# A change to a kernel

A Trainium2 kernel in raw Bass. Each change is traced through the code before it is run; then its result is given, and at the end why.

## The inputs

From the reference program:

~~~python
D_MODEL = 1024
BATCH = 1
SEQ = 512
DEPTH = 1
DEC_BATCH = 8
DEC_SEQ = 1
PAST_LEN = 4096
PAGE_SIZE = 128
A_WIDTH = D_MODEL
A_GROUPS = 8
A_GROUP_DIM = A_WIDTH // A_GROUPS
A_CHUNK = 128
B_DK = 128
B_DV = 128
B_HEADS = D_MODEL // B_DV
B_QK = B_HEADS * B_DK
B_V = B_HEADS * B_DV
C_QKV = 2 * B_QK + B_V
B_CONV = 4
B_CHUNK = 64
N_MEM = 256
M_HEADS = 4
M_HEAD_DIM = D_MODEL // M_HEADS
M_Q = M_HEADS * M_HEAD_DIM
N_GROUPS = 4
EXP_PER_GROUP = 8
N_EXPERTS = N_GROUPS * EXP_PER_GROUP
TOP_K = 2
D_EXPERT = 512
EPS = 1e-6
PROJ_SIZES = (A_WIDTH, A_WIDTH, C_QKV, B_V, B_HEADS, B_HEADS, M_Q, 3 * D_MODEL)
PROJ_WIDTH = 2 * A_WIDTH + C_QKV + B_V + 2 * B_HEADS + M_Q + 3 * D_MODEL
kernel_name = 'hybrid_gmlp_gdn_memxattn_hiermoe_step'
F32 = jnp.float32
~~~

The reference program's inputs, by name, type and shape:

~~~text
x_prompt: float32 [1, 512, 1024]
x_sample: float32 [8, 1, 1024]
mem_prompt: float32 [1, 256, 1024]
cache_mem_k: float32 [1, 8, 256, 4, 256]
cache_mem_v: float32 [1, 8, 256, 4, 256]
state_gdn: float32 [1, 8, 8, 128, 128]
state_conv: float32 [1, 8, 3, 3072]
norm_mix: float32 [1, 1024]
w_in: float32 [1, 1024, 10256]
b_gate: float32 [1, 3072]
w_s: float32 [1, 8, 128, 128]
b_s: float32 [1, 8, 128]
norm_a_v: float32 [1, 1024]
w_conv: float32 [1, 4, 3072]
a_log: float32 [1, 8]
dt_bias: float32 [1, 8]
norm_gdn_out: float32 [1, 128]
norm_mem: float32 [1, 1024]
w_mem_kv: float32 [1, 1024, 2048]
w_o: float32 [1, 1024, 1024]
norm_ffn: float32 [1, 1024]
w_router_group: float32 [1, 1024, 4]
b_router_group: float32 [1, 4]
w_router_expert: float32 [1, 1024, 32]
b_router_expert: float32 [1, 32]
w_exp_gate: float32 [1, 4, 8, 1024, 512]
w_exp_up: float32 [1, 4, 8, 1024, 512]
w_exp_down: float32 [1, 4, 8, 512, 1024]
norm_final: float32 [1024]
~~~

## The kernel

This version passes the check below. Parts that the changes do not touch are left out, as marked.

~~~python
from contextlib import ExitStack
import numpy as np
import concourse.bass as bass
from concourse import mybir
F32 = mybir.dt.float32
F32R = mybir.dt.float32r
BF16 = mybir.dt.bfloat16
I32 = mybir.dt.int32
ALU = mybir.AluOpType
ACT = mybir.ActivationFunctionType
AX = mybir.AxisListType
D = 1024
SEQ = 512
NS = 8
T = SEQ + NS
HALF = T // 2
KD = D // 128
NM = 256
NH = 8
MH = 4
CH = 128
NCH = SEQ // CH
BLK = 256
NG, EPG = 4, 8
NE = NG * EPG
DE = 512
CAP = 64
TT, NT = 104, 5
EPS = 1e-6
NPAIR = NE // 2
SC = 2 * KD
BLOCKS = [("av", 4), ("au", 4), ("mk", 4), ("mv", 4), ("ga", 4), ("qm", 4), ("gb", 4), ("z", 4),
          ("gc", 4), ("qkv", 12), ("wo", 4)]
BLOCK_KIND = [name for name, n in BLOCKS for _ in range(n)]
FIRST_BLOCK = {name: BLOCK_KIND.index(name) for name, _ in BLOCKS}
NBLK = len(BLOCK_KIND)
WO_BLOCK = FIRST_BLOCK["wo"]
WO_TILE = 2 * WO_BLOCK
QKV_TILE = 2 * FIRST_BLOCK["qkv"]
CONST = {}
# ... lines 41 to 47 stand in the diff
NCONST = _at
PARAM = {}
# ... lines 50 to 56 left out
def make_constants():
    c = np.zeros((128, NCONST), np.float32)
    p, f = np.arange(128)[:, None], np.arange(128)[None, :]
    def put(name, value):
        a, b = CONST[name]
        c[:, a:b] = value
# ... lines 63 to 69 left out
    put("merge", np.concatenate([below(s) for s in (2, 4, 8, 16, 32, 64)], axis=1))
    put("slots", np.arange(CAP))
    put("rounds", CAP * np.arange(1, 9))
# ... lines 73 to 78 stand in the diff
    return c
def make_schedule():
    after = {}
    def put(j, *events):
        after.setdefault(j, []).extend(events)
# ... lines 84 to 136 left out
def build_step(nc, a, o):
    ctx = ExitStack()
    with ctx:
        def sem(name):
            return ctx.enter_context(nc.semaphore(name))
# ... lines 142 to 151 left out
        def place(name, shape, region, off=0, dt=F32):
            return nc.alloc_sbuf_tensor_at(name, shape, dt, offset=base + 4 * (words[region] + off))
        def fixed(name, shape, dt=F32):
# ... lines 155 to 160 left out
        consts = fixed("consts", [128, NCONST])
        params = fixed("params", [128, NPARAM])
        rstd = fixed("rstd", [128, T])
# ... lines 164 to 180 left out
        n_rounds = fixed("n_rounds", [1, 8], I32)
        def const(name, rows=128):
            x, y = CONST[name]
            return consts[0:rows, x:y]
        def param(name, i=None, n=1):
            x, y = PARAM[name]
            return params[:, x:y] if i is None else params[:, x + i:x + i + n]
# ... lines 188 to 208 left out
        x1 = place("x1", [128, KD, T], "M")
# ... lines 210 to 212 left out
        h2 = place("h2", [128, KD, T], "ZG")
        ht_h = place("ht_h", [128, KD, T], "HT", 0, F32R)
# ... lines 215 to 225 stand in the diff
        xpad = [place(f"xpad{i}", [128, 528], "CQ", i * 528) for i in range(2)]
        cacc = [place(f"cacc{i}", [128, T], "CQ", 1056 + i * T) for i in range(2)]
        cvs = place("cvs", [128, 24, 4, NS], "CQ", 2112)
        cvs_sum = place("cvs_sum", [128, 24, NS], "CQ", 2880)
        s_rows = place("s_rows", [128, 2, 1024], "CQ", 0)
        s_kq = place("s_kq", [128, NS, 32], "MKV", 3336)
        s_sv = place("s_sv", [128, 2, NH, NS], "CQ", 2048)
# ... lines 233 to 238 stand in the diff
        ext = place("ext", [128, 24, 4, NS], "MKV", 1024)
        convp = place("convp", [128, 24, 3], "MKV", 1792)
# ... lines 241 to 250 left out
        k_tok = place("k_tok", [NS, NH, 128], "RAW")
        u_tok = place("u_tok", [NS, NH, 128], "RAW", 1024)
        u_diag = [place(f"u_diag{i}", [NS, NS, 128], "RAW", 2048 + 1024 * i) for i in range(2)]
# ... lines 254 to 260 stand in the diff
        moe_at = [0]
        def moe_buf(name, shape, dt=F32):
            t = place(name, shape, "MKV", 864 + moe_at[0], dt)
            moe_at[0] += (int(np.prod(shape[1:])) // (2 if dt == BF16 else 1) + 7) // 8 * 8
            assert moe_at[0] <= 4096 - 864
            return t
# ... lines 267 to 271 left out
        oh2 = moe_buf("oh2", [TT, NT, EPG])
        w8 = moe_buf("w8", [TT, NT, EPG])
        prod32 = moe_buf("prod32", [TT, NT, NG, EPG])
        comb = moe_buf("comb", [TT, NT, NE])
# ... lines 276 to 282 stand in the diff
        zoff = [0]
        def moe_z(name, shape, dt=F32):
            t = place(name, shape, "ZG", zoff[0], dt)
# ... lines 286 to 302 stand in the diff
                for h in range(2)]
        const_in = sem("const_in")
# ... lines 305 to 308 left out
        tile_mm = sem("tile_mm")
        psum_free = [sem(f"psum_free{i}") for i in range(3)]
        tile_act = sem("tile_act")
        sq_ready, rstd_ready = sem("sq_ready"), sem("rstd_ready")
# ... lines 313 to 321 left out
        out_mem, out_av, out_conv, out_st, out_y = (sem(n) for n in
# ... lines 323 to 337 left out
        delta_act = [sem(f"delta_act{i}") for i in range(2)]
        st_zero = sem("st_zero")
# ... lines 340 to 360 stand in the diff
        act_chain = sem("act_chain")
        block = ctx.enter_context(nc.Block())
# ... lines 363 to 373 left out
        def _(sp):
# ... lines 375 to 379 left out
            def load_kv(n):
                if n >= 4:
                    sp.wait_ge(kv_used, n - 3)
                src = a["cache_k"][n] if n < NS else a["cache_v"][n - NS]
                sp.dma_start(kv_ring[:, n % 4, :], src).then_inc(kv_loaded[n % 4], 16)
            def pair(w, e, n):
                return a[w][bass.ds(e, n)].rearrange("o p (k n) -> p o k n", o=n, n=DE if w != "w_down" else D)
            def load_pair(e, used=None):
                if used is not None:
                    sp.wait_ge(gate_mm, used)
# ... lines 390 to 410 left out
            for ev in SCHEDULE:
# ... lines 412 to 443 left out
                elif ev[0] == "conv_s":
# ... lines 445 to 448 left out
                    sp.wait_ge(tile_mm, WO_TILE)
# ... lines 450 to 474 left out
            sp.wait_ge(rounds_set, 1)
            rounds = sp.value_load(n_rounds[0:1, 0:1], min_val=1, max_val=9)
            with sp.If(rounds > 1):
# ... lines 478 to 487 stand in the diff
            sp.wait_ge(out_conv, 32)
            sp.wait_ge(out_s0, 16)
        @block.tensor
        def _(pe):
            mm = nc.tensor.matmul
# ... lines 493 to 496 left out
            def sum_rows(out, src, ready, base_count, n, start=0):
                for k in range(KD):
                    pe.wait_ge(ready, base_count + k + 1)
                    for hf in range(2):
                        w = n // 2
                        last = mm(out[:, hf, 0:w], const("ones"), src[:, k, hf * w:(hf + 1) * w],
                                  start=(k == 0), stop=(k == KD - 1))
                return last
            def tile(j):
# ... lines 506 to 529 left out
                cs = slice(i * 128, (i + 1) * 128)
# ... lines 531 to 551 left out
            def delta(c):
# ... lines 553 to 573 left out
                        last = nc.tensor.transpose(out[:, u, :], src(4 * hh + u, u), const("ident"))
# ... lines 575 to 660 left out
                                lambda h, u: dl[hh][10][:, u, :])
                each("wk", wk)
# ... lines 663 to 732 stand in the diff
                    cs = slice(hf * 512, (hf + 1) * 512)
                    for f in range(DE // 128):
                        last = two(pp[2][:, hf, :], act_t[:, f, :], e_down[0][:, f, cs], e_down[1][:, f, cs],
                                   f == 0, f == DE // 128 - 1)
                    last.then_inc(y_mm, 1)
            pe.wait_ge(const_in, 32)
            for ev in SCHEDULE:
# ... lines 740 to 742 left out
                elif e == "x_sumsq":
                    begin(ev)
                    sum_rows(side, x_sq, sq_ready, 0, T).then_inc(side_mm, 1)
                elif e == "m_sumsq":
                    begin(ev)
                    sum_rows(side, mem_sq, sq_ready, 8, NM).then_inc(side_mm, 1)
                elif e == "a_sumsq":
                    begin(ev)
                    sum_rows(side, a_sq, a_sq_ready, 0, T).then_inc(side_mm, 1)
# ... lines 752 to 903 left out
                elif e in ("sd_ktok", "sd_utok"):
# ... lines 905 to 907 left out
                    for h in range(NH):
                        src = s_u[:, h, :] if e == "sd_utok" else qkv[:, NH + h, SEQ:T]
# ... lines 910 to 946 left out
                elif e == "f_sum":
# ... lines 948 to 953 left out
                    if k == KD - 1:
                        last.then_inc(fin_mm, 1)
                elif e == "router":
                    pe.wait_ge(wr_split, 1)
                    pe.wait_ge(h_lo, 32)
                    narrow(pp[0][0:NG + NE], w_r_h, w_r_l, hr_h, hr_l).then_inc(router_mm, 1)
                    pe.wait_ge(lg_t_ready, 1)
                    for t in range(NT):
                        last = nc.tensor.transpose(pp[0][0:TT, 0, t * (NG + NE):(t + 1) * (NG + NE)],
                                                   lg_t[:, t * TT:(t + 1) * TT],
                                                   const("ident", NG + NE)[:, 0:NG + NE])
                    last.then_inc(logits_mm, 1)
# ... lines 966 to 972 stand in the diff
                            last = nc.tensor.transpose(
                                pp[1 + t % 3][0:TT, k // 4, (k % 4) * 128:(k % 4 + 1) * 128],
                                h2[:, k, t * TT:(t + 1) * TT], const("ident"))
                        last.then_inc(ht_mm, 1)
                elif e == "rank":
# ... lines 978 to 983 left out
                    for s in range(NT):
                        last = mm(pp[0][:, 1, 160:160 + NE], ones_b[:], hit[:, s, :],
# ... lines 986 to 1003 stand in the diff
            chain = [0]
            def link(ins):
                chain[0] += 1
                ins.then_inc(act_chain, 1)
                act.wait_ge(act_chain, chain[0])
            def split_hi(b):
                act.wait_ge(raw_loaded[b % 2], 16 * (b // 2 + 1))
                if b >= 2:
                    act.wait_ge(tile_mm, 2 * (b - 1))
                fn(w_h[b % 2][:], raw[b % 2][:], ACT.Copy).then_inc(hi_ready, 1)
            def squares(dst, src, done):
                for k in range(KD):
                    fn(dst[:, k, :], src[:, k, :], ACT.Square).then_inc(done, 1)
            def root_mean(ps, n, w):
                dst = rstd[:, 0:w].rearrange("p (a n) -> p a n", a=2)
                link(fn(dst, ps[:, :, 0:w // 2], ACT.Ln, bias=const("eps"), scale=1.0 / n))
                return fn(rstd[:, 0:w], rstd[:, 0:w], ACT.Exp, scale=-0.5)
            def tile(j):
# ... lines 1022 to 1028 left out
                if what in ("av", "au"):
                    act.wait_ge(tile_mm, j + 1)
                    dst = av if what == "av" else au
                    fn(whole(dst[:, t, :]), ps, ACT.Gelu_apprx_tanh).then_inc(psum_free[j % 3], 1)
                elif what in ("ga", "gc"):
                    act.wait_ge(tile_mm, j + 1)
# ... lines 1035 to 1059 left out
            for ev in SCHEDULE:
# ... lines 1061 to 1161 left out
                elif e == "delta":
# ... lines 1163 to 1171 left out
                    for hh in range(2):
                        wp(hh, "turn_k")
                        for step, w_, dst in (("kb", dec_kb, 5), ("kd", dec_kd, 6)):
                            for u in range(4):
                                last = fn(dl[hh][dst][:, u, :], bank[hh][0][:, u, :], ACT.Copy,
                                          scale=w_[:, c, 4 * hh + u:4 * hh + u + 1])
                            last.then_inc(delta_act[hh], 1)
                        wp(hh, "turn_v")
                        for u in range(4):
                            last = fn(dl[hh][7][:, u, :], bank[hh][1][:, u, :], ACT.Copy,
                                      scale=beta[:, c, 4 * hh + u:4 * hh + u + 1])
# ... lines 1183 to 1192 left out
                elif e == "o_sum":
# ... lines 1194 to 1203 left out
                    link(fn(orn[:].rearrange("p (a n) -> p a n", a=2), pp[0][0:16, :, 0:HALF], ACT.Ln,
                            bias=const("eps", 16), scale=1.0 / 128))
                    fn(orn[:], orn[:], ACT.Exp, scale=-0.5).then_inc(on_rows, 1)
# ... lines 1207 to 1210 left out
                elif e == "m_split":
                    for k in range(KD):
                        act.wait_ge(on_done, k + 1)
                        fn(ht_h[:, k, :], mrg[:, k, :], ACT.Copy).then_inc(h_hi, 1)
                    act.wait_ge(wr_loaded, 16)
                    fn(w_r_h[:], w_r[:], ACT.Copy).then_inc(wr_hi, 1)
                elif e == "f_sum":
                    k = ev[1]
                    act.wait_ge(x1_ready, k + 1)
                    fn(h2[:, k, :], x1[:, k, :], ACT.Square).then_inc(sq_ready, 1)
                elif e == "f_sumsq":
                    nc.scalar.preload_act_table_set("natural_log_exp_and_others")
                    act.wait_ge(fin_mm, 1)
                    root_mean(pp[3], D, T).then_inc(rstd_ready, 1)
                    for k in range(KD):
                        act.wait_ge(h_norm, 16 + k + 1)
                        fn(hr_h[:, k, :], h2[:, k, :], ACT.Copy).then_inc(h_hi, 1)
                elif e == "router":
                    act.wait_ge(router_mm, 1)
                    fn(lg_t[:].rearrange("p (a n) -> p a n", a=2), pp[0][0:NG + NE, :, 0:HALF], ACT.Copy)\
                        .then_inc(lg_t_ready, 1)
                    act.wait_ge(lg_ready, 1)
# ... lines 1233 to 1254 stand in the diff
                            for j in range(2):
# ... lines 1256 to 1280 stand in the diff
            pool.wait_ge(const_in, 32)
            for ev in SCHEDULE:
                e = ev[0]
                if e == "tile":
# ... lines 1285 to 1290 left out
                    elif what == "gc":
                        out_of_psum(pool, j)
                        tt(mrg[:, t, :], mrg[:, t, :], qc[:, t, :], ALU.add).then_inc(gc_added, 1)
# ... lines 1294 to 1309 left out
                elif e == "x_sumsq":
                    pool.wait_ge(ws_loaded, 32)
                    tt(ws_t[:], ws_t[:], const("triu").rearrange("p (o n) -> p o n", o=1)
                       .to_broadcast([128, NH, CH]), ALU.mult).then_inc(ws_masked, 1)
                elif e == "ba":
                    pool.wait_ge(wba_hi, 1)
                    tt(w_ba_l[:], w_ba[:], w_ba_h[:].bitcast(F32), ALU.subtract).then_inc(wba_split, 1)
                elif e == "sd_outer":
# ... lines 1318 to 1320 left out
                    tt(s0[:, h, :, :], s0[:, h, :, :], s_bc[:, 1, :, h:h + 1].to_broadcast([128, NS, 128]),
                       ALU.mult).then_inc(sd_dec, 1)
# ... lines 1323 to 1328 stand in the diff
            ts_ = nc.vector.tensor_scalar
            stt = nc.vector.scalar_tensor_tensor
            copy = nc.vector.tensor_copy
            chain = [0]
            def link(ins):
                chain[0] += 1
                ins.then_inc(dve_chain, 1)
                dve.wait_ge(dve_chain, chain[0])
            def weights_lo(b):
                dve.wait_ge(hi_ready, b + 1)
                tt(w_l[b % 2][:], raw[b % 2][:], w_h[b % 2][:].bitcast(F32), ALU.subtract).then_inc(lo_ready, 1)
            def normed(dst, src, gain, n, done):
                for k in range(KD):
                    stt(dst[:, k, :], src[:, k, :], param(gain, k), rstd[:, 0:n], ALU.mult, ALU.mult)\
                        .then_inc(done, 1)
# ... lines 1344 to 1352 left out
            def split_lo(lo, hi, src, at):
                for k in range(KD):
                    dve.wait_ge(h_hi, at + k + 1)
                    tt(lo[:, k, :], src[:, k, :], hi[:, k, :].bitcast(F32), ALU.subtract).then_inc(h_lo, 1)
# ... lines 1357 to 1399 left out
            for ev in SCHEDULE:
# ... lines 1401 to 1665 left out
                elif e == "router":
# ... lines 1667 to 1693 left out
                    tt(r8[:, :, 4:8, 1], gl, wide(g_top, 4), ALU.subtract).then_inc(lg_ready, 1)
# ... lines 1695 to 1705 left out
                    o4 = one4.rearrange("p t (g o) -> p t g o", o=1).to_broadcast([TT, NT, NG, EPG])
                    def over_groups(x):
                        return x[:].rearrange("p t (o x) -> p t o x", o=1).to_broadcast([TT, NT, NG, EPG])
# ... lines 1709 to 1727 stand in the diff
                             hit[:], ALU.add, ALU.mult))
                    link(ts_(rank[:, :, 0:NE], rank[:, :, 0:NE], -1.0, None, ALU.add))
                    link(ts_(rank[:, :, NE:NE + 2], rank[:, :, 0:2], -float(CAP), None, ALU.add))
                    link(nc.vector.tensor_reduce(cnt[:, 0:1], pp[0][:, 1, 160:160 + NE], AX.X, ALU.max))
# ... lines 1732 to 1796 stand in the diff
    from concourse.bass_utils import run_bass_kernel_spmd as _run
# ... lines 1798 to 1806 left out
    part = {n: w_in[:, edge[i]:edge[i + 1]] for i, n in
# ... lines 1808 to 1820 left out
        axis=1)
    def rows(w, n):
        return w.reshape(NE, n, 128, -1).transpose(0, 2, 1, 3).reshape(NE, 128, -1)
# ... lines 1824 to 1858 left out
~~~

## The check

Each version is built for the chip and then run in the instruction-level simulator with its race detector on. The run must end, and the outputs must be finite and agree with the reference within bounds. A version can fail by a data race, a semaphore race, a deadlock, NaN or inf, wrong values, a read of memory that it has not written, or a refusal by the build. The simulator fills memory that was never written with NaN and refuses most reads of bytes that still belong to an earlier tile.

## Change 1, to the kernel above

~~~diff
--- before.py
+++ after.py
@@ -41,7 +41,7 @@
 _at = 0
 for _n, _w in [("ident", 128), ("ones", 128), ("triu", 128), ("strict", 128), ("first_t", 128),
                ("merge", 6 * 128), ("slots", CAP), ("rounds", 8), ("desc4", 4), ("desc8", 8),
-               ("eps", 1),
+               ("eps", 1), ("tok_hi", NT), ("tok_lo", NT),
                ("pick", 31), ("q_scale", 1), ("q_scale_all", 1)]:
     CONST[_n] = (_at, _at + _w)
     _at += _w
@@ -73,6 +73,9 @@
     put("desc4", np.arange(4, 0, -1))
     put("desc8", np.arange(8, 0, -1))
     put("eps", EPS)
+    tok = np.arange(128)[:, None] + TT * np.arange(NT)[None, :] + 1
+    put("tok_hi", tok // 256 * 256)
+    put("tok_lo", tok % 256)
     put("pick", np.arange(31) == 15)
     put("q_scale", np.where(p < NH, -0.5 * np.log(128.0), 0.0))
     put("q_scale_all", -0.5 * np.log(128.0))
@@ -215,11 +218,9 @@
         ht_l = place("ht_l", [128, KD, T], "HT", 8 * T, F32R)
         dl = [[place(f"dl{h}_{n}", [128, 4, 128], "HT", (11 * h + n) * 512) for n in range(11)]
               for h in range(2)]
-        h2p = [place(f"h2p{i}", [TT, NT, D], "HT", i * NT * D // 2, BF16) for i in range(3)]
-        h2r = [place(f"h2r{i}", [TT, D], "HT", 3 * NT * D // 2 + i * D) for i in range(2)]
-        lg_t = place("lg_t", [NG + NE, T], "HT", 3 * NT * D // 2 + 2 * D)
-        y_hi = place("y_hi", [128, D], "HT", 3 * NT * D // 2 + 2 * D, F32R)
-        y_lo = place("y_lo", [128, D], "HT", 3 * NT * D // 2 + 3 * D, F32R)
+        h2_tok = place("h2_tok", [TT, NT, D], "HT")
+        xg = [place(f"xg{i}", [128, D], "HT", NT * D + i * D) for i in range(2)]
+        lg_t = place("lg_t", [NG + NE, T], "HT", NT * D + 2 * D)
         mem = place("mem", [128, KD, NM], "CQ")
         mem_sq = place("mem_sq", [128, KD, NM], "CQ", 2048)
         qc = place("qc", [128, KD, T], "CQ")
@@ -233,6 +234,7 @@
         l2sq = [place(f"l2sq{i}", [128, SEQ], "CQ", 3072 + i * SEQ) for i in range(2)]
         osq = [place(f"osq{i}", [128, T], "HT", (8 + i) * T) for i in range(4)]
         x_res = place("x_res", [128, KD, T], "CQ")
+        y_sb = [place(f"y_sb{i}", [128, D], "CQ", i * D) for i in range(2)]
         mk = place("mk", [128, KD, NM], "MKV")
         mv = place("mv", [128, 2, D], "MKV", 2048)
         st = place("st", [128, NH, 128], "MKV")
@@ -254,7 +256,8 @@
         s0 = place("s0", [128, NH, NS, 128], "SPL")
         hr_h = place("hr_h", [128, KD, T], "RAW", 0, F32R)
         hr_l = place("hr_l", [128, KD, T], "RAW", KD * T, F32R)
-        fsq = place("fsq", [128, KD, T], "RA")
+        fsq = [place(f"fsq{i}", [128, KD, TT], "RAW", KD * TT * i) for i in range(2)]
+        yt = place("yt", [TT, NT, 2, D], "RA")
         e_gate = place("e_gate", [128, 2, KD, DE], "RA")
         e_up = place("e_up", [128, 2, KD, DE], "RAW")
         e_down = [place("e_down0", [128, DE // 128, D], "RA", 8192), place("e_down1", [128, DE // 128, D], "RAW", 8192)]
@@ -276,7 +279,7 @@
         strict_b = moe_buf("strict_b", [TT, TT], BF16)
         ones_b = moe_buf("ones_b", [TT, 128], BF16)
         hit = moe_buf("hit", [TT, NT, NE], BF16)
-        comb3 = moe_buf("comb3", [TT, NT, NE, 3], BF16)
+        vals = moe_buf("vals", [TT, NT, NE + 2, 6], BF16)
         comb_r = moe_buf("comb_r", [TT, NT, NE])
         rank = moe_buf("rank", [TT, NT, NE + 2])
         cnt = moe_buf("cnt", [128, NE + 16])
@@ -286,17 +289,19 @@
             zoff[0] += (int(np.prod(shape[1:])) // (2 if dt == BF16 else 1) + 7) // 8 * 8
             assert zoff[0] <= 8 * T, name
             return t
-        sel = [moe_z(f"sel{i}", [TT, NT, 2, CAP], BF16) for i in range(2)]
+        sel = moe_z("sel", [TT, NT, 2, CAP], BF16)
         xt = moe_z("xt", [128, KD, 128])
         sg = moe_z("sg", [128, DE])
         act_r = moe_z("act_r", [128, DE])
         act_t = moe_z("act_t", [128, DE // 128, 128])
-        slot_w = moe_z("slot_w", [128, 8])
-        pair_w = moe_z("pair_w", [TT, NT, 2, 3], BF16)
-        ident_b = moe_z("ident_b", [128, 128], BF16)
-        sel_t = [moe_z("sel_t0", [128, T], F32R),
-                 place("sel_t1", [128, T], "HT", 3 * NT * D // 2 + 4 * D, F32R)]
-        fill = moe_z("fill", [1, 8])
+        slot_w = [moe_z(f"slot_w{i}", [128, 1]) for i in range(2)]
+        slot_v = moe_z("slot_v", [128, 6])
+        slot_n = moe_z("slot_n", [128, 4])
+        rows_of = [moe_z(f"rows_of{i}", [128, 2], I32) for i in range(2)]
+        pair_v = moe_z("pair_v", [TT, NT, 2, 6], BF16)
+        fill = moe_z("fill", [128, 16])
+        h2_rows = nc.dram_tensor("h2_rows", (T, D), F32).ap()
+        y_rows = nc.dram_tensor("y_rows", (2 * T, D), F32).ap()
         pp = [ctx.enter_context(nc.psum_tensor(f"pp{i}", [128, 2, 512], F32)) for i in range(4)]
         side = pp[3]
         bank = [[pp[2 * h + i // 2][:, i % 2, :].rearrange("p (u n) -> p u n", u=4) for i in range(4)]
@@ -340,21 +345,23 @@
         xres_loaded, wr_loaded, wr_hi, wr_split = (sem(n) for n in
                                                    ("xres_loaded", "wr_loaded", "wr_hi", "wr_split"))
         x1_ready = sem("x1_ready")
-        router_mm, ht_mm, ht_hi, ht_lo = sem("router_mm"), sem("ht_mm"), sem("ht_hi"), sem("ht_lo")
+        router_mm, ht_mm, ht_out, h2_stored = sem("router_mm"), sem("ht_mm"), sem("ht_out"), sem("h2_stored")
         lg_ready, lg_exp, hit_ready, rank_mm, rounds_set = (sem(n) for n in (
             "lg_ready", "lg_exp", "hit_ready", "rank_mm", "rounds_set"))
         eg_loaded, eu_loaded = sem("eg_loaded"), sem("eu_loaded")
         ed_loaded = [sem(f"ed_loaded{i}") for i in range(2)]
-        sc_free = sem("sc_free")
-        sel_ready, pair_w_ready, gather_mm, xt_ready = (sem(n) for n in ("sel_ready", "pair_w_ready",
-                                                                         "gather_mm", "xt_ready"))
-        slot_w_ready, y_hi_ready = sem("slot_w_ready"), sem("y_hi_ready")
+        sel_ready, rows_mm, rows_ready = sem("sel_ready"), sem("rows_mm"), sem("rows_ready")
+        xg_loaded = [sem(f"xg_loaded{i}") for i in range(2)]
+        xt_mm, xt_ready = sem("xt_mm"), sem("xt_ready")
         gate_mm, gu_mm, silu_done, act_ready = (sem(n) for n in ("gate_mm", "up_mm", "silu_done", "act_ready"))
-        at_mm, at_out, y_mm, y_out = (sem(n) for n in ("act_turned_mm", "act_turned_out", "y_mm", "y_out"))
-        selt_mm, selt_out, sc_mm = (sem(n) for n in ("sel_turned_mm", "sel_turned_out", "sc_mm"))
+        at_mm, at_out, y_mm = sem("act_turned_mm"), sem("act_turned_out"), sem("y_mm")
+        y_act, y_dve = sem("y_left_half"), sem("y_right_half")
+        y_stored, y_free, xg_clear = sem("y_stored"), sem("y_free"), sem("xg_clear")
+        row_step = sem("row_step")
+        yt_loaded = [sem(f"yt_loaded{i}") for i in range(NT)]
+        y_sum, yt_mm, x2_ready = sem("y_sum"), sem("y_turned_mm"), sem("x2_ready")
         lg_t_ready, logits_mm = sem("lg_t_ready"), sem("logits_mm")
         sd_rows, sd_rows_out = sem("sd_rows"), sem("sd_rows_out")
-        ht_part, ht_mid = sem("ht_part"), sem("ht_mid")
         fin_mm, fin_sq, fin_done, rank_moved = (sem(n) for n in (
             "fin_mm", "fin_sq", "fin_done", "rank_moved"))
         dve_chain = sem("dve_chain")
@@ -478,10 +485,16 @@
                 with sp.Fori(1, rounds) as r:
                     with sp.Fori(0, NPAIR) as p:
                         load_pair(p * 2, r * NPAIR + p)
-            for k in range(KD):
-                sp.wait_ge(fin_done, k + 1)
-                sp.dma_start(o["y"][:, k * T:(k + 1) * T], x1[:, k, :]).then_inc(out_y, 16)
-            sp.wait_ge(out_y, 16 * KD)
+            sp.wait_ge(y_mm, rounds * (2 * NPAIR))
+            sp.wait_ge(y_free, rounds * NPAIR + 2)
+            for t in range(NT):
+                sp.dma_start(yt[:, t, :, :], y_rows.rearrange("(c t p) n -> t p c n", c=2, t=NT)[t])\
+                    .then_inc(yt_loaded[t], 16)
+            for t in range(NT):
+                sp.wait_ge(fin_done, t + 1)
+                sp.dma_start(o["y"].rearrange("p (k n) -> p k n", k=KD)[:, :, t * TT:(t + 1) * TT],
+                             x1[:, :, t * TT:(t + 1) * TT]).then_inc(out_y, 16)
+            sp.wait_ge(out_y, 16 * NT)
             sp.wait_ge(out_mem, 32)
             sp.wait_ge(out_av, 16)
             sp.wait_ge(out_st, 16)
@@ -663,70 +676,47 @@
                 each("uu", uu)
                 each("oo", oo)
                 each("ss", ss)
-            def gather(n, j):
+            def slot_rows(n):
                 pe.wait_ge(sel_ready, n + 1)
+                for t in range(NT):
+                    last = mm(pp[3][:, 0, 0:12], sel[:, t, :, :].rearrange("p a n -> p (a n)"),
+                              pair_v[:, t, :, :].rearrange("p a n -> p (a n)"), start=(t == 0), stop=(t == NT - 1))
+                last.then_inc(rows_mm, 1)
+            def turn_tokens(i, count):
+                pe.wait_ge(xg_loaded[i], count)
                 for k in range(KD):
-                    i = 0
-                    for t in range(NT):
-                        for src in h2p:
-                            last = mm(pp[0][:, k // 4, (k % 4) * 128:(k % 4 + 1) * 128],
-                                      src[:, t, k * 128:(k + 1) * 128], sel[j][:, t, :, :],
-                                      start=(i == 0), stop=(i == 3 * NT - 1))
-                            i += 1
-                last.then_inc(gather_mm, 1)
-            def scatter(n, j, s0_, s1_):
-                for s in range(s0_, s1_):
-                    dc, hf = s // 2, s % 2
-                    pe.wait_ge(sc_free, n * SC + s + 1)
-                    for part in (y_hi, y_lo):
-                        last = mm(pp[3][:, s % 2, 0:HALF], part[:, dc * 128:(dc + 1) * 128],
-                                  sel_t[1 - j][:, hf * HALF:(hf + 1) * HALF],
-                                  start=(part is y_hi), stop=(part is y_lo))
-                    last.then_inc(sc_mm, 1)
+                    last = nc.tensor.transpose(pp[0][:, k // 4, (k % 4) * 128:(k % 4 + 1) * 128],
+                                               xg[i][:, k * 128:(k + 1) * 128], const("ident"))
+                last.then_inc(xt_mm, 1)
             def two(out, lhs, w0, w1, start, stop):
                 for i, w in enumerate((w0, w1)):
                     rows = slice(i * CAP, (i + 1) * CAP)
                     last = mm(out[rows], lhs[:, rows], w, start=start, stop=stop, skip_group_check=True)
                 return last
-            def experts(n, j):
+            def experts(q, j):
+                n = q * 2 + j
                 pe.wait_ge(xt_ready, n + 1)
                 pe.wait_ge(eg_loaded, (n + 1) * 16)
                 for k in range(KD):
                     last = two(pp[1][:, 0, :], xt[:, k, :], e_gate[:, 0, k, :], e_gate[:, 1, k, :],
                                k == 0, k == KD - 1)
-                    if k == KD - 1:
-                        last.then_inc(gate_mm, 1)
-                    if k == 2:
-                        pe.wait_ge(y_out, n + 1)
-                    if k >= 3:
-                        scatter(n, j, k - 3, k - 2)
+                last.then_inc(gate_mm, 1)
+                pe.wait_ge(rows_ready, n + 1)
+                slot_rows(n + 1)
                 pe.wait_ge(eu_loaded, (n + 1) * 16)
                 for k in range(KD):
                     last = two(pp[1][:, 1, :], xt[:, k, :], e_up[:, 0, k, :], e_up[:, 1, k, :],
                                k == 0, k == KD - 1)
-                    if k == KD - 1:
-                        last.then_inc(gu_mm, 1)
-                    scatter(n, j, KD - 3 + k, KD - 2 + k)
-                pe.wait_ge(pair_w_ready, n + 1)
-                pe.wait_ge(silu_done, n + 1)
-                for t in range(NT):
-                    one = sel[j][:, t, :, :].rearrange("p a n -> p (a n)")
-                    mm(pp[1][:, 0, 0:6], one, pair_w[:, t, :, :].rearrange("p a n -> p (a n)"),
-                       start=(t == 0), stop=(t == NT - 1))
-                for t in range(NT):
-                    one = sel[j][:, t, :, :].rearrange("p a n -> p (a n)")
-                    dst = pp[2][:, 0, t * TT:(t + 1) * TT] if t < 4 else pp[2][:, 1, 0:TT]
-                    last = mm(dst, one, ident_b[0:TT, 0:TT], start=True, stop=True)
-                last.then_inc(selt_mm, 1)
-                gather(n + 1, 1 - j)
+                last.then_inc(gu_mm, 1)
+                turn_tokens(1 - j, (q + 1 + j) * 16)
                 pe.wait_ge(act_ready, n + 1)
                 for f in range(DE // 128):
-                    last = nc.tensor.transpose(pp[1][:, 0, f * 128:(f + 1) * 128], act_r[:, f * 128:(f + 1) * 128],
+                    last = nc.tensor.transpose(pp[3][:, 1, f * 128:(f + 1) * 128], act_r[:, f * 128:(f + 1) * 128],
                                                const("ident"))
                 last.then_inc(at_mm, 1)
-                scatter(n, j, SC - 3, SC)
                 pe.wait_ge(at_out, n + 1)
-                pe.wait_ge(selt_out, n + 1)
+                pe.wait_ge(y_act, n + 1)
+                pe.wait_ge(y_dve, n + 1)
                 for i in range(2):
                     pe.wait_ge(ed_loaded[i], (n + 1) * 16)
                 for hf in range(2):
@@ -966,7 +956,7 @@
                 elif e == "h_turn":
                     for t in range(ev[1], ev[2]):
                         if t >= 3:
-                            pe.wait_ge(ht_lo, t - 2)
+                            pe.wait_ge(ht_out, t - 2)
                         for k in range(KD):
                             if t == 0:
                                 pe.wait_ge(h_norm, 16 + k + 1)
@@ -986,18 +976,29 @@
                                   start=(s == 0), stop=(s == NT - 1))
                     last.then_inc(rank_mm, 1)
                 elif e == "moe":
-                    pe.wait_ge(ht_lo, NT)
+                    pe.wait_ge(ht_out, NT)
                     pe.wait_ge(rounds_set, 1)
                     rounds = pe.value_load(n_rounds[0:1, 0:1], min_val=1, max_val=9)
-                    gather(0, 0)
+                    slot_rows(0)
+                    turn_tokens(0, 16)
                     with pe.Fori(0, rounds) as r:
                         with pe.Fori(0, NPAIR // 2) as p:
                             for j in range(2):
-                                experts((r * (NPAIR // 2) + p) * 2 + j, j)
-                    pe.wait_ge(y_out, rounds * NPAIR + 1)
-                    scatter(rounds * NPAIR, 0, 0, SC)
+                                experts(r * (NPAIR // 2) + p, j)
                 elif e == "final":
-                    sum_rows(pp[0], fsq, fin_sq, 0, T).then_inc(fin_mm, 1)
+                    for t in range(NT):
+                        pe.wait_ge(y_sum, t + 1)
+                        if t >= 2:
+                            pe.wait_ge(x2_ready, t - 1)
+                        for k in range(KD):
+                            last = nc.tensor.transpose(pp[t % 2][:, k // 4, (k % 4) * TT:(k % 4 + 1) * TT],
+                                                       yt[:, t, 0, k * 128:(k + 1) * 128], const("ident", TT)[:, 0:TT])
+                        last.then_inc(yt_mm, 1)
+                        pe.wait_ge(fin_sq, t + 1)
+                        for k in range(KD):
+                            last = mm(pp[2 + t % 2][:, 0, 0:TT], const("ones"), fsq[t % 2][:, k, :],
+                                      start=(k == 0), stop=(k == KD - 1))
+                        last.then_inc(fin_mm, 1)
         @block.scalar
         def _(act):
             fn = nc.scalar.activation
@@ -1233,22 +1234,17 @@
                     link(fn(r8[:, :, 4:8, 0], r8[:, :, 4:8, 1], ACT.Exp))
                     fn(r8[:, :, 0:1, 3], r8[:, :, 0:1, 2], ACT.Exp).then_inc(lg_exp, 1)
                 elif e == "h_turn":
-                    def middle(t):
-                        act.wait_ge(ht_part, t + 1)
-                        fn(h2p[1][:, t, :], h2r[t % 2][:], ACT.Copy).then_inc(ht_mid, 1)
                     for t in range(ev[1], ev[2]):
                         act.wait_ge(ht_mm, t + 1)
-                        fn(h2p[0][:, t, :].rearrange("p (a n) -> p a n", a=2), pp[1 + t % 3][0:TT], ACT.Copy)\
-                            .then_inc(ht_hi, 1)
-                        if t > ev[1]:
-                            middle(t - 1)
-                    middle(ev[2] - 1)
+                        fn(h2_tok[:, t, :].rearrange("p (a n) -> p a n", a=2), pp[1 + t % 3][0:TT], ACT.Copy)\
+                            .then_inc(ht_out, 1)
                 elif e == "moe":
                     act.wait_ge(rounds_set, 1)
                     rounds = act.value_load(n_rounds[0:1, 0:1], min_val=1, max_val=9)
                     def tokens(n):
-                        act.wait_ge(gather_mm, n + 1)
+                        act.wait_ge(xt_mm, n + 1)
                         fn(xt[:].rearrange("p (a k) n -> p a (k n)", a=2), pp[0][:], ACT.Copy).then_inc(xt_ready, 1)
+                    fn(fill[:, 0:1], const("eps"), ACT.Copy).then_inc(y_act, 1)
                     tokens(0)
                     with act.Fori(0, rounds) as r:
                         with act.Fori(0, NPAIR // 2) as p:
@@ -1256,25 +1252,26 @@
                                 n = (r * (NPAIR // 2) + p) * 2 + j
                                 act.wait_ge(gate_mm, n + 1)
                                 fn(sg[:], pp[1][:, 0, :], ACT.Silu).then_inc(silu_done, 1)
-                                act.wait_ge(selt_mm, n + 1)
-                                fn(sel_t[j][:, 0:4 * TT], pp[2][:, 0, 0:4 * TT], ACT.Copy)
-                                fn(sel_t[j][:, 4 * TT:T], pp[2][:, 1, 0:TT], ACT.Copy).then_inc(selt_out, 1)
                                 tokens(n + 1)
                                 act.wait_ge(at_mm, n + 1)
-                                fn(act_t[:].rearrange("p a n -> p (a n)"), pp[1][:, 0, :], ACT.Copy)\
+                                fn(act_t[:].rearrange("p a n -> p (a n)"), pp[3][:, 1, :], ACT.Copy)\
                                     .then_inc(at_out, 1)
-                                act.wait_ge(slot_w_ready, n + 1)
-                                for hf in range(2):
-                                    act.wait_ge(y_mm, n * 2 + hf + 1)
-                                    fn(y_hi[:, hf * 512:(hf + 1) * 512], pp[2][:, hf, :], ACT.Copy,
-                                       scale=slot_w[:, 0:1]).then_inc(y_hi_ready, 1)
+                                act.wait_ge(rows_ready, n + 1)
+                                act.wait_ge(y_free, n + 1)
+                                act.wait_ge(y_mm, n * 2 + 1)
+                                fn(y_sb[j][:, 0:512], pp[2][:, 0, :], ACT.Copy, scale=slot_w[j][:, 0:1])\
+                                    .then_inc(y_act, 1)
                 elif e == "final":
-                    for k in range(KD):
-                        act.wait_ge(sc_free, rounds * (NPAIR * SC) + 2 + 2 * (k + 1))
-                        fn(fsq[:, k, :], x1[:, k, :], ACT.Square).then_inc(fin_sq, 1)
                     nc.scalar.preload_act_table_set("natural_log_exp_and_others")
-                    act.wait_ge(fin_mm, 2)
-                    root_mean(pp[0], D, T).then_inc(rstd_ready, 1)
+                    for t in range(NT):
+                        act.wait_ge(x2_ready, t + 1)
+                        if t >= 2:
+                            act.wait_ge(fin_mm, t)
+                        fn(fsq[t % 2][:], x1[:, :, t * TT:(t + 1) * TT], ACT.Square).then_inc(fin_sq, 1)
+                        act.wait_ge(fin_mm, t + 2)
+                        rs = rstd[:, t * TT:(t + 1) * TT]
+                        link(fn(rs, pp[2 + t % 2][:, 0, 0:TT], ACT.Ln, bias=const("eps"), scale=1.0 / D))
+                        fn(rs, rs, ACT.Exp, scale=-0.5).then_inc(rstd_ready, 1)
         @block.gpsimd
         def _(pool):
             tt = nc.gpsimd.tensor_tensor
@@ -1323,6 +1320,43 @@
                 elif e == "m_split":
                     pool.wait_ge(wr_hi, 1)
                     tt(w_r_l[:], w_r[:], w_r_h[:].bitcast(F32), ALU.subtract).then_inc(wr_split, 1)
+                elif e == "moe":
+                    pool.wait_ge(tile_mm, 2 * NBLK)
+                    for i in range(2):
+                        nc.gpsimd.memset(xg[i][:], 0.0).then_inc(xg_clear, 1)
+                    for t in range(NT):
+                        pool.wait_ge(ht_out, t + 1)
+                        nc.gpsimd.dma_start(h2_rows[t * TT:(t + 1) * TT, :], h2_tok[:, t, :]).then_inc(h2_stored, 16)
+                    pool.wait_ge(rounds_set, 1)
+                    rounds = pool.value_load(n_rounds[0:1, 0:1], min_val=1, max_val=9)
+                    def fetch(i):
+                        nc.gpsimd.indirect_dma_start(
+                            xg[i][:], None, h2_rows, bass.IndirectOffsetOnAxis(rows_of[i][:, 0:1], 0),
+                            bounds_check=T - 1, oob_is_err=False).then_inc(xg_loaded[i], 16)
+                    def tick(i):
+                        return tt(fill[:, 4 + i:5 + i], fill[:, 3:4], fill[:, 3:4], ALU.mult)
+                    pool.wait_ge(xg_clear, 2)
+                    pool.wait_ge(h2_stored, 16 * NT)
+                    pool.wait_ge(rows_ready, 1)
+                    fetch(0)
+                    nc.gpsimd.memset(fill[:, 1:2], 0.0).then_inc(y_free, 1)
+                    nc.gpsimd.memset(fill[:, 3:4], 0.0).then_inc(y_free, 1)
+                    pool.wait_ge(y_free, 2)
+                    with pool.Fori(0, rounds) as r:
+                        with pool.Fori(0, NPAIR // 2) as p:
+                            for j in range(2):
+                                n = (r * (NPAIR // 2) + p) * 2 + j
+                                pool.wait_ge(rows_ready, n + 2)
+                                tick(3 * j)
+                                fetch(1 - j)
+                                pool.wait_ge(y_act, n + 2)
+                                pool.wait_ge(y_dve, n + 2)
+                                tick(3 * j + 1)
+                                nc.gpsimd.indirect_dma_start(
+                                    y_rows, bass.IndirectOffsetOnAxis(rows_of[j][:, 1:2], 0), y_sb[j][:], None,
+                                    bounds_check=2 * T - 1, oob_is_err=False).then_inc(y_stored, 16)
+                                pool.wait_ge(y_stored, (n + 1) * 16)
+                                tick(3 * j + 2).then_inc(y_free, 1)
         @block.vector
         def _(dve):
             tt = nc.vector.tensor_tensor
@@ -1709,19 +1743,19 @@
                     link(tt(comb[:].rearrange("p t (g x) -> p t g x", g=NG), over_groups(w8), o4, ALU.mult))
                     tt(hit[:].rearrange("p t (g x) -> p t g x", g=NG), over_groups(ing), o4, ALU.mult)\
                         .then_inc(hit_ready, 1)
-                elif e == "h_turn":
-                    def low(t):
-                        dve.wait_ge(ht_mid, t + 1)
-                        tt(h2p[2][:, t, :], h2r[t % 2][:], h2p[1][:, t, :], ALU.subtract).then_inc(ht_lo, 1)
-                    for t in range(ev[1], ev[2]):
-                        dve.wait_ge(ht_hi, t + 1)
-                        if t >= 2:
-                            dve.wait_ge(ht_lo, t - 1)
-                        tt(h2r[t % 2][:].rearrange("p (a n) -> p a n", a=2), pp[1 + t % 3][0:TT],
-                           h2p[0][:, t, :].rearrange("p (a n) -> p a n", a=2), ALU.subtract).then_inc(ht_part, 1)
-                        if t > ev[1]:
-                            low(t - 1)
-                    low(ev[2] - 1)
+                    link(tt(prod32[:], over_groups(oh2), o4, ALU.mult))
+                    def val(i, n=NE):
+                        return vals[:, :, 0:n, i:i + 1].rearrange("p t e o -> p t (e o)")
+                    def per_token(name):
+                        return const(name, TT).rearrange("p (t o) -> p t o", o=1).to_broadcast([TT, NT, NE])
+                    link(copy(val(0), comb[:]))
+                    link(tt(comb_r[:], comb[:], val(0), ALU.subtract))
+                    link(copy(val(1), comb_r[:]))
+                    tt(val(2), comb_r[:], val(1), ALU.subtract)
+                    copy(val(3), per_token("tok_hi"))
+                    copy(val(4), per_token("tok_lo"))
+                    link(ts_(val(5), prod32[:].rearrange("p t g x -> p t (g x)"), float(T), None, ALU.mult))
+                    copy(vals[:, :, NE:NE + 2, :], vals[:, :, 0:2, :])
                 elif e == "rank":
                     dve.wait_ge(rank_mm, 1)
                     link(stt(rank[:, :, 0:NE], pp[0][0:TT, 1, 0:NT * NE].rearrange("p (t n) -> p t n", t=NT), 1.0,
@@ -1732,65 +1766,69 @@
                     link(ts_(cnt[:, 8:16], const("rounds"), cnt[:, 0:1], None, ALU.is_lt))
                     link(nc.vector.tensor_reduce(cnt[:, 1:2], cnt[:, 8:16], AX.X, ALU.add))
                     ts_(n_rounds[0:1, 0:1], cnt[0:1, 1:2], 1.0, None, ALU.add).then_inc(rounds_set, 1)
-                    nc.vector.memset(fill[:, 0:1], 0.0).then_inc(sc_free, 2)
                 elif e == "moe":
                     dve.wait_ge(rounds_set, 1)
                     dve.wait_ge(ht_mm, NT)
                     rounds = dve.value_load(n_rounds[0:1, 0:1], min_val=1, max_val=9)
                     slots = const("slots", TT).rearrange("p (o a n) -> p o a n", o=1, a=1)\
                         .to_broadcast([TT, NT, 2, CAP])
-                    def one_hot(n, j, ex):
+                    def one_hot(ex):
                         at_ = rank[:, :, bass.ds(ex, 2)].rearrange("p t (e o) -> p t e o", o=1)
-                        tt(sel[j][:], slots, at_.to_broadcast([TT, NT, 2, CAP]), ALU.is_equal).then_inc(sel_ready, 1)
-                    def add_back(n, s0_, s1_):
-                        for s in range(s0_, s1_):
-                            dc, hf = s // 2, s % 2
-                            dve.wait_ge(sc_mm, n * SC + s + 1)
-                            xs = x1[:, dc, hf * HALF:(hf + 1) * HALF]
-                            tt(xs, pp[3][:, s % 2, 0:HALF], xs, ALU.add).then_inc(sc_free, 1)
-                    one_hot(0, 0, 0)
-                    copy(ident_b[:], const("ident"))
-                    c3 = [comb3[:, :, :, i:i + 1].rearrange("p t e o -> p t (e o)") for i in range(3)]
-                    link(copy(c3[0], comb[:]))
-                    link(tt(comb_r[:], comb[:], c3[0], ALU.subtract))
-                    link(copy(c3[1], comb_r[:]))
-                    link(tt(c3[2], comb_r[:], c3[1], ALU.subtract))
-                    for dst in (y_hi[:], y_lo[:], sel_t[1][:]):
-                        last = ts_(dst, consts[:, 0:dst.shape[1]], 0.0, None, ALU.mult)
-                    last.then_inc(y_out, 1)
+                        copy(pair_v[:], vals[:, :, bass.ds(ex, 2), :])
+                        tt(sel[:], slots, at_.to_broadcast([TT, NT, 2, CAP]), ALU.is_equal).then_inc(sel_ready, 1)
+                    def rows(n, j):
+                        dve.wait_ge(rows_mm, n + 1)
+                        for i in range(2):
+                            half = slice(i * CAP, (i + 1) * CAP)
+                            last = copy(slot_v[half, :], pp[3][half, 0, 6 * i:6 * i + 6])
+                        last.then_inc(row_step, 1)
+                        dve.wait_ge(row_step, n * 3 + 1)
+                        nc.vector.tensor_reduce(slot_w[j][:], slot_v[:, 0:3], AX.X, ALU.add)
+                        nc.vector.tensor_reduce(slot_n[:, 0:1], slot_v[:, 3:5], AX.X, ALU.add)
+                        nc.vector.tensor_reduce(slot_n[:, 1:2], slot_v[:, 3:6], AX.X, ALU.add).then_inc(row_step, 1)
+                        dve.wait_ge(row_step, n * 3 + 2)
+                        ts_(slot_n[:, 2:4], slot_n[:, 0:2], 0.0, 4096.0, ALU.is_equal, ALU.mult).then_inc(row_step, 1)
+                        dve.wait_ge(row_step, n * 3 + 3)
+                        stt(rows_of[j][:], slot_n[:, 0:2], -1.0, slot_n[:, 2:4], ALU.add, ALU.add)\
+                            .then_inc(rows_ready, 1)
+                    nc.vector.memset(fill[:, 2:3], 0.0).then_inc(y_dve, 1)
+                    one_hot(0)
+                    rows(0, 0)
                     with dve.Fori(0, rounds) as r:
                         with dve.Fori(0, NPAIR // 2) as p:
                             for j in range(2):
                                 n = (r * (NPAIR // 2) + p) * 2 + j
-                                ex = p * 4 + j * 2
-                                dve.wait_ge(gather_mm, n + 1)
-                                one_hot(n + 1, 1 - j, ex + 2)
-                                copy(pair_w[:], comb3[:, :, bass.ds(ex, 2), :]).then_inc(pair_w_ready, 1)
-                                add_back(n, 0, SC - 3)
-                                dve.wait_ge(selt_mm, n + 1)
-                                for i in range(2):
-                                    rows = slice(i * CAP, (i + 1) * CAP)
-                                    last = nc.vector.tensor_reduce(slot_w[rows, 0:1], pp[1][rows, 0, 3 * i:3 * i + 3],
-                                                                   AX.X, ALU.add)
-                                last.then_inc(slot_w_ready, 1)
+                                one_hot(p * 4 + j * 2 + 2)
+                                dve.wait_ge(y_act, n + 1)
+                                dve.wait_ge(y_free, n + 2)
+                                rows(n + 1, 1 - j)
                                 dve.wait_ge(silu_done, n + 1)
                                 dve.wait_ge(gu_mm, n + 1)
                                 tt(act_r[:], pp[1][:, 1, :], sg[:], ALU.mult).then_inc(act_ready, 1)
-                                add_back(n, SC - 3, SC)
-                                dve.wait_ge(slot_w_ready, n + 1)
-                                for hf in range(2):
-                                    dve.wait_ge(y_hi_ready, n * 2 + hf + 1)
-                                    cs = slice(hf * 512, (hf + 1) * 512)
-                                    last = stt(y_lo[:, cs], pp[2][:, hf, :], slot_w[:, 0:1], y_hi[:, cs].bitcast(F32),
-                                               ALU.mult, ALU.subtract)
-                                last.then_inc(y_out, 1)
+                                dve.wait_ge(y_mm, n * 2 + 2)
+                                ts_(y_sb[j][:, 512:], pp[2][:, 1, :], slot_w[j][:, 0:1], None, ALU.mult)\
+                                    .then_inc(y_dve, 1)
                         dve.wait_ge(sel_ready, (r + 1) * NPAIR + 1)
                         ts_(rank[:], rank[:], -float(CAP), None, ALU.add).then_inc(rank_moved, 1)
                         dve.wait_ge(rank_moved, r + 1)
-                    add_back(rounds * NPAIR, 0, SC)
                 elif e == "final":
-                    dve.wait_ge(rstd_ready, 2)
-                    normed(x1, x1, "norm_final", T, fin_done)
+                    for t in range(NT):
+                        dve.wait_ge(yt_loaded[t], 16)
+                        tt(yt[:, t, 0, :], yt[:, t, 0, :], yt[:, t, 1, :], ALU.add).then_inc(y_sum, 1)
+                        def finish(t):
+                            dve.wait_ge(rstd_ready, 2 + t)
+                            for k in range(KD):
+                                xs = x1[:, k, t * TT:(t + 1) * TT]
+                                last = stt(xs, xs, param("norm_final", k), rstd[:, t * TT:(t + 1) * TT],
+                                           ALU.mult, ALU.mult)
+                            last.then_inc(fin_done, 1)
+                        if t:
+                            finish(t - 1)
+                        dve.wait_ge(yt_mm, t + 1)
+                        xs = x1[:, :, t * TT:(t + 1) * TT].rearrange("p (a k) n -> p a k n", a=2)
+                        tt(xs, pp[t % 2][:, :, 0:4 * TT].rearrange("p a (k n) -> p a k n", k=4), xs, ALU.add)\
+                            .then_inc(x2_ready, 1)
+                    finish(NT - 1)
 def kernel(**inputs):
     import numpy as _np
     import concourse.bacc as _bacc
~~~

### Trace

1. The hunks in order.
- Constants: `tok_hi`, `tok_lo`, five columns each.
- HT: `h2_tok` at 0, `xg` at 5120, `lg_t` at 7168. CQ: `y_sb` at 0 and 1024. RAW: two `fsq`. RA: `yt`.
- `comb3` becomes `vals` in MKV. The ZG scratch is redrawn. DRAM tensors `h2_rows` and `y_rows` are new.
- Semaphores are renamed. SP reloads `yt` and stores y in five slices.
- PE: `slot_rows` into `pp[3]` bank 0, `turn_tokens` into `pp[0]`, activation transposes into `pp[3]` bank 1, new tail.
- ACT: one `h_turn` copy, half of y, sliced final. Pool: memsets, row stores, gathers, scatters. DVE: `vals`, `rows`, other half of y, sliced final.

2. Space. ZG words: sel 320, xt 1024, sg 512, act_r 512, act_t 512, slot_w 16, slot_v 8, slot_n 8, rows_of 16, pair_v 32, fill 16. That is 2976, below 4160. HT ends at 7168 + 520 = 7688, inside `ht_l`'s end at 8320. `yt` takes 10240 words; RA already holds 8192 + 4096. `fsq` takes 1664 words of RAW. `vals` takes 510 words against the old 240; the complete MKV sum needs omitted allocations. Consts grow 40 bytes.

3. Are the row numbers exact in bf16? tok runs 1 to 520. `tok_hi` is 0, 256 or 512, `tok_lo` is below 256, and 520 = 65 * 8; all fit 8 significant bits. The weight is split in three parts. A full slot gives index tok - 1 and the same plus 520 for the second choice. An empty slot gives 0 - 1 + 4096 = 4095, above both bounds, so it is skipped. The fp32 results go to an I32 output by `stt`. Exact.

4. Is `vals` complete before the wrap copy? `link(ts_(val(5)...` waits after val 2, 3 and 4 were issued on the same engine. The Trainium skill's PSUM page gives strict FIFO, but its VectorE page warns that a read after write needs a semaphore; the link on the later instruction supplies it. The wrap copy itself is followed by the many links of `rank` before `pair_v` reads it. `copy(val(1))` is linked before val 2. Closed.

5. ZG lies over `h2`. DVE waits `ht_mm` NT before writing sel. ACT writes `fill[:, 0:1]` after its last `h_turn`, so PE has read all h2, and router_mm followed h_lo 32. Pool writes fill after `rows_ready` 1. The three use separate columns. HT: pool clears xg after `tile_mm` 2*NBLK, when the PE reads of ht are complete; ACT writes `h2_tok` after ht_mm, later on PE. `lg_t` now lies inside ht_l, but is written after router_mm, later than the wo tiles.

6. `h_turn`: tile 3 reuses `pp[1]` after `ht_out` 1, tile 4 reuses `pp[2]` after 2. ACT is the only reader left. Five stores share `h2_stored`, and only the full 80 is awaited, before the first gather.

7. First trip, n=0. DVE `one_hot(0)`, PE `slot_rows(0)`, DVE `rows(0,0)` with row_step 1, 2, 3 and rows_ready 1. Pool gathers xg[0], count 16; PE `turn_tokens(0, 16)`; ACT xt_ready 1. Gate runs, then rows_ready 1, `slot_rows(1)` on sel_ready 2. DVE set sel_ready 2 after rows_mm 1, so pair_v and sel were free. DVE then needs y_act 1 and y_free 2, both from the priming increments. rows_ready 2 starts fetch(1), xg_loaded[1] 16, matching `(q + 1 + j) * 16`. No cycle: y needs y_act 1 and y_dve 1, also primed.

8. Middle, n=5, j=1. `rows(6, 0)` overwrites rows_of[0] and slot_w[0], last used by pair 4. y_free 7 = 2 + 5 means scatters 0 to 4 have landed; y_act 6 = 1 + 5 means ACT finished pair 4. The gather that used rows_of[0] was consumed by PE before y of pair 4. Fetch(0) overwrites xg[0], read by the transposes for pair 4; y of pair 4 came later on PE and pool awaited it. Can two gathers share a semaphore count? The same chain puts PE's wait before the next gather. Count for xg[0] at q=2, j=1: (2+1+1)*16 = 64, the initial one plus three. Correct.

9. y_sb[1] at n=5: ACT needs y_free 6 = 2 + 4, scatters 0 to 3 landed, pair 3 being the last user. DVE already has y_free 7. Pool's scatter waits y_act 7 and y_dve 7, and `y_stored` 96 before y_free. Only one scatter is in flight, so its count is unambiguous.

10. PSUM. pp[1] bank 0: gate n follows xt_ready n+1, issued after ACT's Silu of n-1. Bank 1: PE passed act_ready of n-1. pp[3] bank 0: rewritten after rows_ready n+1, bank 1 after at_out. pp[0]: rewritten after xt_ready. pp[2]: y_act and y_dve n+1. ACT reading pp[2] bank 0 while PE writes bank 1 is a different bank. xt is replaced after xt_mm, behind the up matmuls; act_t after at_mm, behind the previous y; act_r after y_mm of n-1; sg after the product, through at_mm.

11. Round end, n=15: ex = 12 + 2 + 2 = 16 at p=3? With 8 double trips, p=7, j=1 gives 28 + 2 + 2 = 32; the p=3 value is mid-round. Columns 32 and 33 of rank hold ranks minus 64 and vals 32, 33 copy experts 0, 1, so the prefetch suits the next round. `sel_ready` 17 precedes the rank shift, and `rank_moved` the next use. The surplus gather is consumed by PE and ACT.

12. NaN? xg is zeroed and `xg_clear` 2 awaited before DMA, so skipped rows stay zero or stale finite, times weight 0. Each token has one first and one second choice, so y_rows rows 0 to 1039 are all scattered over the rounds.

13. Is `fill` on pool ordered? `tick` reads column 3, primed and awaited by y_free 2. Columns 4 to 9 are never read; their rewrites two pairs later come behind pool's `rows_ready` wait, which DVE signals only after its `y_free` wait has covered the earlier ticks. Elementwise SBUF work is legal there.

14. Tail. SP waits y_mm rounds*32 and y_free rounds*16 + 2, so RA weights are consumed and rows landed. `"(c t p) n -> t p c n"` gives row c*520 + t*104 + p, right. DVE adds, PE transposes into 416 columns of a bank. fin_mm starts at 1: square t=2 needs 2, meaning slice 0 summed; Ln t needs t+2. rstd_ready starts at 1 and `2 + t` fits. pp reuse at t=2 waits x2_ready 1; pp[2] reuse waits fin_sq 3, behind Ln 0. DVE issues y_sum t before finish(t-1), so PE is fed. At t=4: yt_mm 5, x2_ready 5, fin_sq 5, fin_mm 6, rstd_ready 6, fin_done 5. The add has three free dims, as the existing sel operand has.

15. The riskiest access is `rows(n + 1, 1 - j)` overwriting indices that DMAs read; `dve.wait_ge(y_free, n + 2)` closes it. Omitted lines, such as the first expert loads and the remaining MKV sizes, cannot be judged. No fault emerged, so a pass is forecast, with residual risk in the indirect DMA operands and the unseen MKV neighbours.

Verdict before the run: it passes the check (chance of passing: 80 in 100).

### Result

The version passed the check. It also gave the right result on a Trainium2 chip.

## Why change 1 passed

A near version failed with a data race:

~~~text
RaceCondition: Single-core race (core 0)
READ(slot_v_200) without proper synchronization with prior op WRITE(slot_v_200) which is DVE instruction #752, but this READ is only synchronized with DVE instructions through #751.
Prior Instruction I-10448 : DVE TensorCopy wait:S[rows_mm]>=R[DVE_tmp_10444] out=[dt.float32@slot_v_200_set:[[6, 64], [1, 6]]] in=[dt.float32@pp3_set:[[1024, 64], [1, 6]]] 
Current Instruction I-10451 : DVE TensorReduce wait:S[dve_chain]>=140 out=[dt.float32@slot_w1_199_set:[[1, 128], [1, 1]]] in=[dt.float32@slot_v_200_set:[[6, 128], [1, 3]]] op=AluOpType.add axis=AxisListType.X 
~~~

From that version to this one:

~~~diff
--- before.py
+++ after.py
@@ -358,4 +358,5 @@
         y_act, y_dve = sem("y_left_half"), sem("y_right_half")
         y_stored, y_free, xg_clear = sem("y_stored"), sem("y_free"), sem("xg_clear")
+        row_step = sem("row_step")
         yt_loaded = [sem(f"yt_loaded{i}") for i in range(NT)]
         y_sum, yt_mm, x2_ready = sem("y_sum"), sem("y_turned_mm"), sem("x2_ready")
@@ -1781,9 +1782,12 @@
                             half = slice(i * CAP, (i + 1) * CAP)
                             last = copy(slot_v[half, :], pp[3][half, 0, 6 * i:6 * i + 6])
-                        link(last)
+                        last.then_inc(row_step, 1)
+                        dve.wait_ge(row_step, n * 3 + 1)
                         nc.vector.tensor_reduce(slot_w[j][:], slot_v[:, 0:3], AX.X, ALU.add)
                         nc.vector.tensor_reduce(slot_n[:, 0:1], slot_v[:, 3:5], AX.X, ALU.add)
-                        link(nc.vector.tensor_reduce(slot_n[:, 1:2], slot_v[:, 3:6], AX.X, ALU.add))
-                        link(ts_(slot_n[:, 2:4], slot_n[:, 0:2], 0.0, 4096.0, ALU.is_equal, ALU.mult))
+                        nc.vector.tensor_reduce(slot_n[:, 1:2], slot_v[:, 3:6], AX.X, ALU.add).then_inc(row_step, 1)
+                        dve.wait_ge(row_step, n * 3 + 2)
+                        ts_(slot_n[:, 2:4], slot_n[:, 0:2], 0.0, 4096.0, ALU.is_equal, ALU.mult).then_inc(row_step, 1)
+                        dve.wait_ge(row_step, n * 3 + 3)
                         stt(rows_of[j][:], slot_n[:, 0:2], -1.0, slot_n[:, 2:4], ALU.add, ALU.add)\
                             .then_inc(rows_ready, 1)
~~~

The fragile place is `rows`, which is called inside `dve.Fori`. Its copies write `slot_v`, and reductions on the same engine read it back at once. The Trainium skill's VectorE page says that the DRAIN does not make a same-engine read after write safe, and names a semaphore as one remedy.

The near version used `link(last)`. `chain[0] += 1` runs once, while Python emits the body, so the emitted wait is a constant, as in the message's `S[dve_chain]>=140`. The semaphore keeps growing with every trip, so on a later trip the old count already meets that constant. The message names the pair: I-10448, the `TensorCopy` into `slot_v`, and I-10451, the `TensorReduce` into `slot_w1`, synchronized only through #751 and not #752. It does not print the trip; a repeated one is likely.

Here `last.then_inc(row_step, 1)` is followed by `dve.wait_ge(row_step, n * 3 + 1)`, with `n` built from the loop registers. Each call adds three increments. `rows(0, 0)` waits for 1, 2, 3 and `rows(6, 0)` for 19, 20, 21. At the end of a round `rows(16, 0)` ends at 51, and the next trip's `rows(17, 1)` starts at 52. No earlier trip can meet these waits. The `slot_n` steps are protected in the same way.

The trace in hindsight. The forecast was right. The coverage is partial: step 7 lists "row_step 1, 2, 3" for the call outside the loop only, and the trace never tests whether that wait still binds on a later trip, which is exactly where the near version failed. Step 15 ranks the overwrite of the row indices as riskiest, closed by the `y_free` wait; that guard is real, but it is a different one. Steps 8 and 9 recount correctly: `y_free` 7 is 2 + 5, the gather count 64 is four fetches, and `y_stored` is 96. The placement of `y_sb` over CQ was listed but not followed. The MKV total in step 2 rested on left-out lines; the pass settles that doubt and the one about the indirect DMA operands.

To carry over. When a helper that waits on a Python-counted semaphore is used in a body emitted once under a hardware loop, recount its wait on the second trip. In such a body, a same-engine read-after-write on VectorE that is ordered by a wait on a semaphore that keeps growing needs a target that advances with the loop registers, by exactly the increments per call.
